# A change to a kernel

A Trainium2 kernel in raw Bass. Each change is traced through the code before it is run; then its result is given, and at the end why.

## The inputs

From the reference program:

~~~python
D_MODEL = 1024
BATCH = 1
SEQ = 256
DEPTH = 1
CHUNK = 64
D_MIX = D_MODEL
CONV_WIDTH = D_MIX // 2
CONV_GROUPS = 8
CONV_K = 3
HGRN_WIDTH = D_MIX - CONV_WIDTH
HGRN_HEADS = 4
HGRN_DK = HGRN_WIDTH // HGRN_HEADS
HGRN_DV = HGRN_WIDTH // HGRN_HEADS
N_PROJ_SLOTS = 7
PROJ_WIDTH = 3 * CONV_WIDTH + 4 * HGRN_WIDTH
MEM_LEN = 256
XATTN_HEADS = 4
XATTN_HEAD_DIM = D_MODEL // XATTN_HEADS
N_GROUPS = 4
EXPERTS_PER_GROUP = 4
N_EXPERTS = N_GROUPS * EXPERTS_PER_GROUP
TOPK_IN_GROUP = 2
D_EXPERT = D_MODEL // 2
EPS = 1e-6
D_RNN = 1344
LRU_BLOCKS = 4
LRU_BLOCK_W = D_RNN // LRU_BLOCKS
CONV_W = 4
LRU_C = 8.0
N_HEADS = 16
HEAD_DIM = 64
N_KV_GROUPS = 4
HEADS_PER_GROUP = N_HEADS // N_KV_GROUPS
CMP_BLOCK = 32
CMP_STRIDE = 16
SEL_BLOCK = 64
N_SELECT = 16
WINDOW = 512
PHI_HIDDEN = 256
Q_BLOCK = 32
SEL_FORCED = 1e4
NEG_INF = -1e30
REL_BUCKETS = 32
REL_MAX_DIST = 128
D_FF = 4 * D_MODEL
NORM_EPS = 1e-6
Q_W = N_HEADS * HEAD_DIM
KV_W = N_KV_GROUPS * HEAD_DIM
def setup_inputs(seed=0):
    out = dict(first_inputs(seed))
    for name, value in second_inputs(seed + 1).items():
        if name != "x":
            out[name + "_2"] = value
    return out
def setup_inputs(seed=0):
    import zlib
    import numpy as np
    out = dict(_drawn_inputs(seed))
    spreads = {}
    factors = {'hgrn_norm': 3.069,
     'xattn_norm': 8.0,
     'mem_norm': 8.0,
     'b_group': 59.445,
     'b_expert': 24.98,
     'gate_a_b_2': 8.0,
     'gate_x_b_2': 5.295,
     'phi_k_pe_2': 8.0,
     'phi_v_pe_2': 3.624,
     'q_norm_2': 8.0,
     'kc_norm_2': 8.0,
     'ks_norm_2': 8.0,
     'kw_norm_2': 8.0,
     'ffn_norm': 5.204}
    for name, (base, spread) in spreads.items():
        noise = np.random.default_rng([zlib.crc32(name.encode()), seed]).standard_normal(out[name].shape)
        drawn = base * np.exp(spread * noise) if base else spread * noise
        out[name] = __import__('jax').numpy.asarray(drawn.astype(out[name].dtype))
    for name, factor in factors.items():
        out[name] = (out[name] * factor).astype(out[name].dtype)
    return out
~~~

## The kernel

This version passes the check below. Parts that the changes do not touch are left out, as marked.

~~~python
from contextlib import ExitStack
import numpy as np
import concourse.bass as bass
from concourse import mybir
F32 = mybir.dt.float32
F32R = mybir.dt.float32r
ALU = mybir.AluOpType
ACT = mybir.ActivationFunctionType
AX = mybir.AxisListType
EPS = 1e-6
SLOT = 2048
RING = 4
# ... lines 13 to 17 left out
STEPS = 14
# ... lines 19 to 38 left out
SOURCE = {key: (place, expert, u) for name in ("gate", "up", "down") for x in range(STEPS) for key, place, expert, u in units_of(name, x)}
MIX_OUT = (2, 3, 0, 1)
def unit_plan():
    p = []
    def add(name, js, parts=128, n=2048):
        for j in js:
            p.append(((name, j), parts, n))
    for t in ("hf", "hq", "hi", "k", "v", "hg", "cc", "cx", "cb"):
        add(t, range(4 if t in ("k", "v") else 2))
# ... lines 48 to 50 left out
    for x in range(STEPS + 1):
        for name in ("gate", "up"):
            if x < STEPS:
                add(name, [key[1] for key, _, _, _ in units_of(name, x)])
        if x > 0:
# ... lines 56 to 64 stand in the diff
    add("out2", range(4))
    add("min", range(2))
    for j in range(1, 8):
# ... lines 68 to 74 left out
CST = [("ident", 128), ("ones", 128), ("nh", 16), ("rev", 128), ("sel", 143), ("scan", 256), ("bdiag", 128),
# ... lines 76 to 85 left out
def spans(table):
    out, at = {}, 0
# ... lines 88 to 91 left out
class Two:
    def __init__(self, f, r):
        self.f, self.r = f, r
    def re(self, how, **k):
        return Two(self.f.rearrange(how, **k), self.r.rearrange(how, **k))
# ... lines 97 to 103 left out
        self.n += 1
        return self.n
SEMS = """l_x0 l_x1 l_c l_cb l_s l_sb l_m l_f l_b l_t l_i l_o l_g w0 w1 w2 w3 w4 w5 w6 w7 w8 w_hi w_lo w_lo0 w_used pe_done c_dve c_act c_pool
# ... lines 107 to 120 stand in the diff
FILL_KV = [("k", j, c) for j in range(4) for c in range(2)] + [("v", 2 * j + u, i) for j in range(2) for u in range(2) for i in range(2)]
FILL_MIX = [(t, j, c) for t in ("hg", "cc", "cx", "cb") for j in range(2) for c in range(2)]
def build(nc, x, mem, cst, sml, bcon, fng, moe, weights, table, out):
    plan = unit_plan()
    at = {key: n for n, (key, _, _) in enumerate(plan)}
    offset_of, end = {}, 0
    for key, parts, w in stored():
        offset_of[key] = end
        end += parts * w
# ... lines 130 to 136 stand in the diff
    last = {}
    for n in range(len(plan)):
        allowed = range(RING + 5) if n in extra else range(RING)
        slot = min(allowed, key=lambda a: (last.get(a, -1), a))
        slots.append(slot)
        before.append(last.get(slot))
# ... lines 143 to 145 left out
    with ExitStack() as ctx:
# ... lines 147 to 151 left out
        def at_word(a, n, parts=128):
            names[0] += 1
            t = [nc.alloc_sbuf_tensor_at(f"{c}{names[0]}", [128, n], d, offset=base + 4 * a) for c, d in (("f", F32), ("r", F32R))]
            return Two(t[0][0:parts, :], t[1][0:parts, :])
# ... lines 156 to 168 left out
        XT = place(2048).re("p (c t) -> p c t", c=8)
        XH = place(2048).re("p (c t) -> p c t", c=8)
# ... lines 171 to 173 left out
        area0 = top[0]
        banks = [ctx.enter_context(nc.psum_tensor(f"bank{i}", [128, 512], F32)) for i in range(8)]
# ... lines 176 to 179 left out
        ident = C("ident")
# ... lines 181 to 258 left out
        ge, oh, pick, o1, o2 = (ex4[:, n] for n in range(5))
# ... lines 260 to 262 left out
        ogi = nc.alloc_sbuf_tensor_at("ogi", [128, 4], mybir.dt.int32, offset=base + 4 * (area0 + area_at[0]))
        room(4)
        HG, HD = ([room(512) for _ in range(2)] for _ in range(2))
        HT_, HTH = ([room2(512).re("p (c s) -> p c s", c=4) for _ in range(2)] for _ in range(2))
        YE, YEH = (room2(1024).re("p (h f) -> p h f", h=2) for _ in range(2))
        area_at[0] = 0
# ... lines 269 to 275 stand in the diff
        later_at = area_at[0]
        XR, XRH = (room2(2048).re("p (c t) -> p c t", c=8) for _ in range(2))
        sqv = XR.f.rearrange("p c t -> p (c t)")
# ... lines 279 to 285 left out
        QK = room(3072)
        QKv = QK.rearrange("p (i h d) -> p i h d", i=2, h=24)
        VS = room(1024).rearrange("p (i s f) -> p i s f", i=2, s=2)
# ... lines 289 to 295 stand in the diff
        PC = PCC[:, 0:1024].rearrange("p (i h c) -> p i h c", i=2, h=16)
# ... lines 297 to 303 stand in the diff
        KDv = KDD.rearrange("p (i s g u d) -> p i s g u d", i=2, s=2, g=4, u=2)
        pe_ = S("pe").rearrange("p (b i) -> p b i", b=2)
        w2 = S("w2").rearrange("p (b f d) -> p b f d", b=2, f=2)
# ... lines 307 to 311 left out
        YB = XNP.re("p (c t) -> p c t", c=8)
        Pb = [QK[:, 768 * a:768 * a + 768] for a in range(4)]
        PTb = [KCN.rearrange("p g u d -> p (g u d)")[:, 0:768], BLP.f[:, 0:768], BLP.f[:, 768:1536], HRP[:, 0:768]]
# ... lines 315 to 327 left out
        rows = [[[small(1) for _ in range(6)] for _ in range(2)] for _ in range(6)]
# ... lines 329 to 336 left out
        SUMS = [0, 4, 8, 12, 16, 24]
        SCALES = [0, 2, 4, 6, 8, 12]
        ORDER = (0, 2, 1, 3)
# ... lines 340 to 347 left out
        bank_at, full = {}, {}
        def high_of(n):
            _, parts, w = plan[n]
            k = number[n] % HIGH
            return highs[0:parts, k * SLOT:k * SLOT + w]
        def slot_of(n):
            _, parts, w = plan[n]
            if slots[n] >= RING:
                return spare[slots[n] - RING][0:parts, 0:w]
            return ring[0:parts, slots[n] * SLOT:slots[n] * SLOT + w]
        def landed(n):
            return s[f"w{slots[n]}"], 16 * (1 + slots[:n].count(slots[n]))
# ... lines 360 to 373 left out
        def _(e):
# ... lines 375 to 377 left out
            begun, ended = set(), set()
# ... lines 379 to 381 left out
            def take(key):
                order = [b for b in rotation[0]]
                while order[rotation[1] % len(order)] in begun:
                    rotation[1] += 1
                b = order[rotation[1] % len(order)]
                rotation[1] += 1
                bank_at[key] = b
                if b in freed:
                    e.wait_ge(s[freed[b][0]], freed[b][1])
                return b
            def mm3(o, lh, ll, rh, rl, start, stop):
                e.matmul(o, lh.r, rh.r, start=start, stop=False)
                e.matmul(o, lh.r, rl.r, start=False, stop=False)
                return e.matmul(o, ll.r, rh.r, start=False, stop=stop)
# ... lines 396 to 439 left out
            def proj_turned(name, q, src, evac):
# ... lines 441 to 448 left out
                wh, wl = high_of(n).re("p (k f) -> p k f", k=8), slot_of(n).re("p (k f) -> p k f", k=8)
# ... lines 450 to 461 left out
            def proj_t(name, j, c, nk, M, src, evac):
                key = (name, j)
                n = at[key]
                let_go()
                if c == 0:
                    b = take(key)
                    begun.add(b)
                    e.wait_ge(s["w_lo"], number[n] + 1)
                b = bank_at[key]
                wh, wl = high_of(n).re("p (k f) -> p k f", k=nk), slot_of(n).re("p (k f) -> p k f", k=nk)
                o = banks[b][0:M, c * 256:c * 256 + 256]
                for k in range(nk):
                    m = mm3(o, wh[:, k, c * M:(c + 1) * M], wl[:, k, c * M:(c + 1) * M], src[1][:, k, :], src[0][:, k, :],
                            k == 0, k == nk - 1)
                if c == 1:
                    m.then_inc(s["w_used"], 1)
                    ended.add(b)
                    freed[b] = (evac, READ_AT[key] if evac in ("ev_a", "ev_d") else j + 1)
            def proj_r(name, j0, u, i, src):
# ... lines 481 to 488 left out
                wh, wl = high_of(n).re("p (k f) -> p k f", k=4), slot_of(n).re("p (k f) -> p k f", k=4)
# ... lines 490 to 525 left out
            def add_back(call, keys, lhs, q=None):
                bs = [take(("add", call, a)) for a in range(4)]
                nk = 2 * len(keys)
                for ui, key in enumerate(keys):
                    n = at[key]
                    e.wait_ge(s["w_lo"], number[n] + 1)
                    wh, wl = high_of(n).re("p (k f) -> p k f", k=2), slot_of(n).re("p (k f) -> p k f", k=2)
# ... lines 533 to 551 left out
            XTT = (XT, XH)
# ... lines 553 to 778 left out
            def tile_in(name, x):
# ... lines 780 to 782 left out
                if x not in PAIRED:
                    for key, _, _, u in units_of(name, x):
# ... lines 785 to 789 left out
                        wh, wl = high_of(n).re("p (k f) -> p k f", k=4), slot_of(n).re("p (k f) -> p k f", k=4)
                        for b, (y, t) in zip(bs, parts):
                            for kk in range(4):
                                if key == ("gate", 0) and y == 0 and kk == 2:
                                    e.wait_ge(s["w_lo"], number[n] + 1)
                                if name == "gate" and y == 0:
                                    e.wait_ge(s["xg_l"], 4 * u + kk + 1)
# ... lines 797 to 800 left out
                        m.then_inc(s["w_used"], 1)
                else:
                    e.wait_ge(s["xg_f"], 2)
                    units = units_of(name, x)
                    for u in range(2):
                        ns = [at[key] for key, _, _, half in units if half == u]
                        for n in ns:
                            e.wait_ge(*landed(n))
                        ws = [slot_of(n).f.rearrange("p (k f) -> p k f", k=4) for n in ns]
                        for kk in range(4):
                            k = 4 * u + kk
                            for a in range(2):
                                m = e.matmul(banks[bs[0]][64 * a:64 * a + 64, :], XG4[:, k, :], ws[a][:, kk, :], start=k == 0, stop=k == 7,
                                             skip_group_check=True)
                                if kk == 3:
                                    m.then_inc(s["w_used"], 1)
                ended.update(bs)
                let_go()
            def turn_hidden(x):
                for y, _ in parts_of(x):
                    b = take(("th", y))
                    e.wait_ge(s["ev_d"], READ_AT["hid", y])
# ... lines 823 to 826 left out
            def tile_out(x, between=None):
                parts, units = parts_of(x), units_of("down", x)
                for y, t in parts:
# ... lines 830 to 832 left out
                    if x not in PAIRED:
                        e.wait_ge(s["ht_l"], hidden_lows(y))
                    else:
                        e.wait_ge(s["ht_h"], y + 1)
                for u in range(2):
                    if x not in PAIRED:
                        n = at[units[u][0]]
                        e.wait_ge(s["w_lo"], number[n] + 1)
                        wh, wl = high_of(n).re("p (k f) -> p k f", k=2), slot_of(n).re("p (k f) -> p k f", k=2)
# ... lines 842 to 851 left out
                        m.then_inc(s["w_used"], 1)
                    else:
                        (y, t), = parts
                        ns = [at[key] for key, _, _, half in units if half == u]
                        for n in ns:
                            e.wait_ge(*landed(n))
                        ws = [slot_of(n).f.rearrange("p (k f) -> p k f", k=2) for n in ns]
                        for a in range(2):
                            f = slice(a * 512, (a + 1) * 512)
                            for kk in range(2):
                                k = 2 * u + kk
                                for half in range(2):
# ... lines 864 to 866 left out
                                    if a == 1 and kk == 1:
                                        m.then_inc(s["w_used"], 1)
# ... lines 869 to 881 left out
            def scatter(t):
                ended.update(bank_at["dn", t, a] for a in range(2))
                let_go()
                for h in range(2):
                    for i in range(2):
                        a = 2 * i + h
                        b = take(("add", 2 + t, a))
                        e.wait_ge(s["pt"], t + 1)
                        e.wait_ge(s["y_l"], 2 * t + h + 1)
# ... lines 891 to 901 left out
            e.wait_ge(s["cmb"], 1)
# ... lines 903 to 924 left out
            for c in range(2):
                proj_t("kcvc", 1, c, 8, 128, XRR, "ev_d")
            for name in ("ksvs", "kwvw", "q2a", "q2b"):
                if name == "kwvw":
# ... lines 929 to 931 left out
                    freed[b] = ("bi_t", 1)
                if name == "q2a":
                    wait_turn(5)
                for u in range(2):
                    for i in range(2):
                        proj_r(name, 0, u, i, XTT if name in ("q2a", "q2b") else XRR)
# ... lines 938 to 974 stand in the diff
                m = e.transpose(banks[b][:, i * 48:(i + 1) * 48], GNT[0:48, i * 128:(i + 1) * 128], ident[0:48, 0:48])
# ... lines 976 to 982 stand in the diff
                        m = e.matmul(banks[b][0:15, p * 256 + g * 64:p * 256 + (g + 1) * 64], HT[:, p, f, g * 15:(g + 1) * 15], w2[:, p, f, :],
                                     start=f == 0, stop=f == 1)
            full["kc"] = done(m)
            freed[b] = ("kc_v", 1)
            for c in range(4):
                b = take(("qt", c))
                e.wait_ge(s["qn"], 2)
                for j in range(2):
                    for i in range(2):
                        m = e.transpose(banks[b][:, (2 * j + i) * 128:(2 * j + i + 1) * 128],
                                        QKv[:, i, 4 * c + 2 * j:4 * c + 2 * j + 2, :].rearrange("p h d -> p (h d)"), ident)
# ... lines 994 to 1109 left out
            def lru(bk):
                n = at["lru", bk]
                let_go()
                e.wait_ge(s["w_lo"], number[n] + 1)
                e.wait_ge(s["xc"], bk + 1)
                wh, wl = (v.re("p (x k f) -> p x k f", x=2, k=3) for v in (high_of(n), slot_of(n)))
# ... lines 1116 to 1130 left out
            def proj_a(jc):
# ... lines 1132 to 1136 left out
                wh, wl = high_of(n).re("p (k f) -> p k f", k=12), slot_of(n).re("p (k f) -> p k f", k=12)
# ... lines 1138 to 1169 left out
            def mlp_out(j):
                e.wait_ge(s["z"], 2 * j + 2)
                for u in range(2):
                    n = at["mout", 2 * j + u]
                    e.wait_ge(s["w_lo"], number[n] + 1)
                    wh, wl = high_of(n).re("p (k f) -> p k f", k=2), slot_of(n).re("p (k f) -> p k f", k=2)
# ... lines 1176 to 1193 left out
        def _(e):
            own = Chain(s["c_act"])
            reads = [0]
            def read_out(key, instruction):
                reads[0] += 1
                assert READ_AT[key] == reads[0], key
                instruction.then_inc(s["ev_a"], 1)
            def high(n):
                if n < len(plan) and split[n]:
                    e.wait_ge(*landed(n))
                    if number[n] >= HIGH:
                        e.wait_ge(s["w_used"], split_unit[number[n] - HIGH] + 1)
                    e.activation(high_of(n).r, slot_of(n).f, ACT.Copy).then_inc(s["w_hi"], 1)
            def ahead(key):
                high(at[key] + 2)
            def square(r, src, a, n=0):
                i, hf = a // 2, a % 2
                number = SUMS[r] + (ORDER.index(a) + 4 * n if r == 4 else ORDER.index(a) if r in (2, 3, 5) else a)
# ... lines 1212 to 1231 left out
            def wait_unit(key):
                e.wait_ge(s["w_used"], at[key] + 1)
# ... lines 1234 to 1329 left out
            def high_of_half(i):
                e.wait_ge(s["yb0"], i + 1)
                e.activation(ORH[half(i)].r, OR[half(i)].f, ACT.Copy).then_inc(s["yb_h"], 1)
# ... lines 1333 to 1335 left out
            e.activation(KDT, banks[bank_at["kdt"]][:, :], ACT.Copy).then_inc(s["kdt"], 1)
# ... lines 1337 to 1355 left out
            def weights_of(h):
                e.wait_ge(s["xs_mx"], h + 1)
# ... lines 1358 to 1361 left out
                m.then_inc(s["xs_e"], 1)
            def turned_shares(h):
                e.wait_ge(s["pe_done"], full["xt", h])
                e.activation(PT[:, :, h, :], banks[bank_at["xt", h]][:, :].rearrange("p (m t) -> p m t", m=2), ACT.Copy).then_inc(s["xt_a"], 1)
# ... lines 1366 to 1376 left out
            for h in range(4):
                e.wait_ge(s["pe_done"], full["xo", h])
                e.activation(OT[pair(h)].f, banks[bank_at["xo", h]][:, :].rearrange("p (c t) -> p c t", c=2), ACT.Copy).then_inc(s["xo_c"], 1)
                e.wait_ge(s["xo_c"], h + 1)
                e.activation(OTH[pair(h)].r, OT[pair(h)].f, ACT.Copy).then_inc(s["xo_h"], 1)
            for j in range(2):
                ahead(("o", j))
            def rows_high(a):
                f = (slice(None), a // 2, slice(512 * (a % 2), 512 * (a % 2) + 512))
                e.activation(XMH.r[f], X[f], ACT.Copy).then_inc(s["xn_h"], 1)
# ... lines 1387 to 1393 left out
            e.activation(XT[tile_cut(1, 0)].f, banks[bank_at["turn", 3, 1]][:, :].rearrange("p (j t) -> p j t", j=4), ACT.Copy).then_inc(s["n_ea"], 1)
# ... lines 1395 to 1401 left out
            def gathered(c):
                e.wait_ge(s["pe_done"], full["xg", c])
                e.activation(XGH.r[:, c, :], banks[bank_at["xg", c]][:, :], ACT.Copy, scale=S("g_ffn")[:, c:c + 1]).then_inc(s["xg_h"], 1)
            def hidden_high(x):
                for y, _ in parts_of(x):
# ... lines 1407 to 1410 left out
                    e.activation(dst, banks[bank_at["th", y]][:, :].rearrange("p (c s) -> p c s", c=4), ACT.Copy).then_inc(s["ht_h"], 1)
            def outcome_high(t):
                if t:
                    e.wait_ge(s["pe_done"], full["add", 1 + t, 3])
                for h in range(2):
# ... lines 1416 to 1419 left out
                    e.activation(YEH.r[:, h, :], banks[bank_at["dn", t, h]][:, :], ACT.Copy).then_inc(s["y_h"], 1)
            def gates(x):
                for y, t in parts_of(x):
# ... lines 1423 to 1426 left out
                    e.wait_ge(s["pt"], t + 1)
                    if y >= 2:
                        e.wait_ge(s["ev_d"], READ_AT["hid", y - 2])
                    read_out(("silu", y), e.activation(HG[y % 2], banks[bank_at["gate", y]][:, :], ACT.Silu, scale=CW[t][:, 4:5]))
            def first_gate_high(part):
                n, f = at["gate", 0], slice(1024 * part, 1024 * part + 1024)
                if part == 0:
                    e.wait_ge(s["w_used"], split_unit[number[n] - HIGH] + 1)
                    e.wait_ge(s["g_w"], 16)
                else:
                    e.wait_ge(*landed(n))
                e.activation(high_of(n)[:, f].r, slot_of(n)[:, f].f, ACT.Copy).then_inc(s["w_hi0" if part == 0 else "w_hi"], 1)
# ... lines 1439 to 1465 left out
            high_and_square(4, 4, OUT2 - 1)
            ahead(("kcvc", 0))
            for a in ORDER:
# ... lines 1469 to 1477 stand in the diff
            ahead(("ksvs", 1))
            for name in ("ksvs", "kwvw", "q2a", "q2b"):
# ... lines 1480 to 1493 stand in the diff
                    else:
                        wait_unit((name, 1))
                    o = banks[bank_at[name, 0, i]][:, :]
                    if name in ("ksvs", "kwvw"):
                        w = int(name == "kwvw")
                        e.wait_ge(s["ev_d"], READ_AT["kcvc", 0])
                        e.activation(QKv[:, i, 16 + 4 * w:20 + 4 * w, :], o[:, 0:256].rearrange("p (g d) -> p g d", g=4), ACT.Copy, scale=rcol[:, i:i + 1])
                        m = e.activation(VS[:, i, w, :], o[:, 256:512], ACT.Copy, scale=rcol[:, i:i + 1])
                    else:
# ... lines 1503 to 1509 stand in the diff
            for i in range(2):
# ... lines 1511 to 1531 stand in the diff
            b = bank_at["kc"]
            for h in range(4):
                e.activation(VC[32 * h:32 * h + 15, :, :], banks[b][0:15, 256:512].rearrange("p (g d) -> p g d", g=4), ACT.Copy)
            e.activation(KCN[0:15, :, 0, :], banks[b][0:15, 0:256].rearrange("p (g d) -> p g d", g=4), ACT.Copy).then_inc(s["kc_v"], 1)
            ahead(("ug", 3))
            gelu_out(3)
            for sg in range(4):
                e.wait_ge(s["pe_done"], full["kt", sg])
                e.activation(KT[:, sg // 2, 2 * (sg % 2):2 * (sg % 2) + 2, :], banks[bank_at["kt", sg]][:, :].rearrange("p (j t) -> p j t", j=2),
                             ACT.Copy, scale=S("kn")[:, sg // 2:sg // 2 + 1]).then_inc(s["kt"], 1)
            ahead(("ug", 4))
# ... lines 1543 to 1547 left out
            for gh in range(2):
                e.wait_ge(s["pe_done"], full["pct", gh])
                e.activation(PCT[:, 2 * gh:2 * gh + 2, :], banks[bank_at["pct", gh]][:, :].rearrange("p (j t) -> p j t", j=2), ACT.Copy).then_inc(s["pct"], 1)
            def turned_p(g):
# ... lines 1552 to 1554 left out
                e.activation(PTb[g % 4][:, 0:256], banks[bank_at["at0", g // 2]][:, 256 * (g % 2):256 * (g % 2) + 256], ACT.Copy).then_inc(s["at_ta"], 1)
                e.wait_ge(s["pe_done"], full["at1", g])
                e.activation(PTb[g % 4][:, 256:768], banks[bank_at["at1", g]][:, :], ACT.Copy).then_inc(s["at_ta"], 1)
# ... lines 1558 to 1571 left out
            def conv_high(bk):
# ... lines 1573 to 1577 left out
                e.activation(XCH[bk % 2].r, XC[of_block(bk)], ACT.Copy).then_inc(s["xc_h"], 1)
            def yb_high(j):
                e.wait_ge(s["at_y"], 2 * j + 2)
                e.activation(YBH[pair(j)].r, YB[pair(j)].f, ACT.Copy).then_inc(s["yb2_h"], 1)
            for p in range(10):
# ... lines 1583 to 1594 left out
                if p >= 2:
                    e.wait_ge(s["pe_done"], full["ao", 2 * p - 3])
                    e.activation(YB.f[:, p - 2, :], banks[bank_at["ao", p - 2]][:, 256:512], ACT.Copy).then_inc(s["at_y"], 1)
# ... lines 1598 to 1607 left out
            def lru_gates(bk):
                R, I, _, _ = lv[bk % 2]
# ... lines 1610 to 1620 left out
            def lru_tanh(bk):
                R, _, T, _ = lv[bk % 2]
# ... lines 1623 to 1635 left out
            def lru_root(bk):
                M = lv[bk % 2][3]
                e.wait_ge(s["lr_m"], bk + 1)
                e.activation(M, M, ACT.Sqrt, scale=-1.0).then_inc(s["lr_sq"], 1)
            def lru_high(bk):
# ... lines 1641 to 1643 left out
                e.activation(GEH[of_block(bk)].r, GE[of_block(bk)].f, ACT.Copy).then_inc(s["gy_h"], 1)
# ... lines 1645 to 1721 left out
        def _(e):
# ... lines 1723 to 1726 left out
            def read_out(key, instruction):
                reads[0] += 1
                assert READ_AT[key] == reads[0], key
                instruction.then_inc(s["ev_d"], 1)
            def low(n):
                if n < len(plan) and split[n]:
                    e.wait_ge(s["w_hi"], number[n] + 1)
                    e.tensor_tensor(slot_of(n).r, slot_of(n).f, high_of(n).r.bitcast(F32), ALU.subtract).then_inc(s["w_lo"], 1)
            def ahead(key):
                low(at[key] + 2)
            def wait_unit(key):
                e.wait_ge(s["w_used"], at[key] + 1)
            def low_of(value, value_high):
                return e.tensor_tensor(value.r, value.f, value_high.r.bitcast(F32), ALU.subtract)
# ... lines 1741 to 1756 left out
                e.tensor_tensor(dst[pair(p)].f, dst[pair(p)].f, banks[bank_at["row", q]][:, 0:256].unsqueeze(1).to_broadcast([128, 2, 256]),
                                ALU.mult).then_inc(s["n_mu"], 1)
# ... lines 1759 to 2045 left out
                e.scalar_tensor_tensor(out=xmx[:, a], in0=xmx[:, a], scalar=-1.0, in1=xsc, op0=ALU.mult, op1=ALU.mult).then_inc(s["xs_mx"], 1)
# ... lines 2047 to 2123 left out
                e.tensor_tensor(O5[:, :, 0:4], o1, o2, ALU.add).then_inc(s["cmb"], 1)
# ... lines 2125 to 2142 left out
                e.tensor_copy(ogi[:, :], order).then_inc(s["og"], 1)
# ... lines 2144 to 2160 left out
            def turned(t):
                b = bank_at["pt", t]
                e.wait_ge(s["pe_done"], full["pt", t])
# ... lines 2164 to 2170 left out
                e.tensor_copy(CW[t], banks[b][:, 256:261]).then_inc(s["pt"], 1)
            def hidden(x):
                for y, t in parts_of(x):
# ... lines 2174 to 2177 left out
                    e.wait_ge(s["ev_a"], READ_AT["silu", y])
                    e.wait_ge(s["pt"], t + 1)
# ... lines 2180 to 2185 left out
            def hidden_low(x):
                for y, _ in () if x in PAIRED else parts_of(x):
                    e.wait_ge(s["ht_h"], y + 1)
                    e.tensor_tensor(HT_[y % 2].r, banks[bank_at["th", y]][:, :].rearrange("p (c s) -> p c s", c=4), HTH[y % 2].r.bitcast(F32),
                                    ALU.subtract).then_inc(s["ht_l"], 1)
            def outcome_low(g):
                for h in range(2):
                    e.wait_ge(s["y_h"], 2 * g + h + 1)
                    e.tensor_tensor(YE.r[:, h, :], banks[bank_at["dn", g, h]][:, :], YEH.r[:, h, :].bitcast(F32), ALU.subtract).then_inc(s["y_l"], 1)
# ... lines 2195 to 2199 left out
                    e.tensor_tensor(xs, banks[bank_at["add", 2 + g, a]][:, :], xs, ALU.add).then_inc(s["x_add"], 1)
            def rows_low(n, a):
                f = (slice(None), a // 2, slice(512 * (a % 2), 512 * (a % 2) + 512))
                e.wait_ge(s["xn_h"], n + 1)
                e.tensor_tensor(XM.r[f], X[f], XMH.r[f].bitcast(F32), ALU.subtract).then_inc(s["xn_l"], 1)
            def strips_out(i):
                e.wait_ge(s["pe_done"], full["rl", i])
                e.tensor_copy(LT[:, i * 128:(i + 1) * 128], banks[bank_at["rl", i]][:, 0:128]).then_inc(s["n_er"], 1)
# ... lines 2208 to 2289 left out
            def scaled_unit(p):
                wait_unit(("kcvc", p))
                o = KDD[:, 512 * p:512 * p + 512].rearrange("p (j t) -> p j t", j=2)
                read_out(("kcvc", p), e.tensor_tensor(o, banks[bank_at["kcvc", p]][:, :].rearrange("p (j t) -> p j t", j=2),
                                                      SCR.unsqueeze(1).to_broadcast([128, 2, 256]), ALU.mult))
            def blocks(p):
                e.wait_ge(s["ev_d"], READ_AT["kcvc", p])
                o = KDD[:, 512 * p:512 * p + 512].rearrange("p (j t) -> p j t", j=2)
                for g in range(4):
                    for par in range(2):
                        lo, hi = 64 * (g % 2), 64 * par
                        src, dst = o[lo:lo + 64, g // 2, :], BL[p].f[hi:hi + 64, :, g, :]
                        for half in range(2):
# ... lines 2303 to 2312 stand in the diff
            ahead(("kcvc", 1))
            e.wait_ge(s["pe_done"], full["row", 4])
            e.tensor_copy(rcol, banks[bank_at["row", 4]][:, 256:258])
            after(own(e.tensor_copy(SCR, banks[bank_at["row", 4]][:, 0:256])))
# ... lines 2317 to 2323 left out
            e.tensor_tensor(PCC[0:16, 1024:1536], banks[bank_at["bi"]][0:16, :], PCC[0:16, 512:1024], ALU.add).then_inc(s["bi_t"], 1)
            ahead(("kwvw", 0))
            blocks(0)
            for name in ("kwvw", "q2a", "q2b"):
                if name != "kwvw":
                    ahead((name, 0))
# ... lines 2330 to 2365 stand in the diff
            e.wait_ge(s["kc_v"], 1)
            after(own(e.tensor_tensor(kq, kr, kr, ALU.mult)))
# ... lines 2368 to 2372 left out
            for c in range(4):
                e.wait_ge(s["pe_done"], full["qt", c])
                e.tensor_scalar(QT[:, 2 * c:2 * c + 2, :], banks[bank_at["qt", c]][:, :].rearrange("p (j t) -> p j t", j=2), S("qn"), 0.125,
                                ALU.mult, ALU.mult).then_inc(s["qt"], 1)
            ahead(("ug", 3))
# ... lines 2378 to 2381 left out
            e.wait_ge(s["bc_z"], 1)
# ... lines 2383 to 2395 left out
            e.wait_ge(s["gn"], 1)
# ... lines 2397 to 2410 left out
            def convolve(j):
                e.wait_ge(s["ev_a"], READ_AT["ur", j])
# ... lines 2413 to 2423 left out
            def yb_low(j):
                e.wait_ge(s["yb2_h"], j + 1)
                low_of(YB[pair(j)], YBH[pair(j)]).then_inc(s["yb2"], 1)
# ... lines 2427 to 2451 left out
            def lru_square(bk):
                R, _, T, M = lv[bk % 2]
# ... lines 2454 to 2456 left out
            def lru_scan(bk):
                R, I, T, _ = lv[bk % 2]
# ... lines 2459 to 2462 left out
            def lru_low(bk):
                e.wait_ge(s["gy_h"], bk + 1)
                low_of(GE[of_block(bk)], GEH[of_block(bk)]).then_inc(s["gy"], 1)
            def gated_b(j):
                wait_unit(("pb", j))
                e.wait_ge(s["ev_a"], READ_AT["gb", j])
# ... lines 2469 to 2511 left out
                e.scalar_tensor_tensor(out=gate_a(j).f, in0=gate_a(j).f, scalar=1.0, in1=banks[bank_at["pa", j]][:, :].rearrange("p (c t) -> p c t", c=2),
                                       op0=ALU.add, op1=ALU.mult).then_inc(s["ga_o"], 1)
# ... lines 2514 to 2547 left out
        def _(e):
# ... lines 2549 to 2611 left out
            def lru_scaled(bk, k):
                _, I, _, M = lv[bk % 2]
# ... lines 2614 to 2634 left out
        def _(e):
# ... lines 2636 to 2638 left out
            for n, (key, parts, w) in enumerate(plan):
# ... lines 2640 to 2644 left out
                if before[n] is not None:
                    e.wait_ge(s["w_used"], before[n] + 1)
                name, j = key
                if key in SOURCE:
                    place_, expert, u = SOURCE[key]
                    if key == ("gate", 0):
                        e.wait_ge(s["og"], 1)
# ... lines 2652 to 2659 left out
                if key == ("gate", 0):
                    e.dma_start(slot_of(n)[:, 0:w // 2].f, src[:, 0:w // 2]).then_inc(s["g_w"], 16)
                    e.dma_start(slot_of(n)[:, w // 2:w].f, src[:, w // 2:w]).then_inc(s[f"w{slots[n]}"], 16)
                else:
                    e.dma_start(slot_of(n).f, src).then_inc(s[f"w{slots[n]}"], 16)
def constants():
    at, n = spans(CST)
# ... lines 2667 to 2690 left out
def kernel(**inputs):
# ... lines 2692 to 2695 left out
    I = {k: _np.asarray(v) for k, v in inputs.items()}
    f32 = _np.float32
    def rows(w, n0, n1, k0=0, k1=None, parts=128):
        w = w[k0:k1, n0:n1]
        return w.reshape(-1, parts, w.shape[1]).transpose(1, 0, 2)
# ... lines 2701 to 2703 left out
    at = 0
# ... lines 2705 to 2710 left out
    def unit(key):
# ... lines 2712 to 2725 left out
        if name in ("gate", "up"):
            return rows(I["w_" + name][0][j // 2], 0, 512, (j % 2) * 512, (j % 2) * 512 + 512)
        if name == "down":
            return rows(I["w_down"][0][j // 2], 0, 1024, (j % 2) * 256, (j % 2) * 256 + 256)
        if name == "kcvc":
            return halves(w_in2, cuts["kc"], j)
        if name in ("ksvs", "kwvw", "q2a", "q2b"):
            c = {"ksvs": cuts["ks"], "kwvw": cuts["kw"], "q2a": cuts["q"], "q2b": cuts["q"] + 512}[name]
            return rows(w_in2, c, c + 512, j * 512, j * 512 + 512)
        if name in ("ur", "ug"):
            return halves(w_in2, cuts[name], j, 224)
        if name in ("ga", "gb"):
            return halves(w_in2, cuts[name], j)
# ... lines 2739 to 2745 stand in the diff
            return halves(I["proj_b_2"][0], 0, j)
        return halves(I["w_mlp_in_2"][0], 0, j)
    weights = _np.concatenate([_np.ascontiguousarray(unit(key)).reshape(-1) for key, _, _ in stored()])
# ... lines 2749 to 2755 left out
    for name, key in (("g_mix", "mix_norm"), ("g_xa", "xattn_norm"), ("g_mem", "mem_norm"), ("g_ffn", "ffn_norm"),
                      ("g_mix2", "norm_mix_2"), ("g_mlp", "norm_mlp_2")):
# ... lines 2758 to 2774 left out
    put("qn", _np.tile(I["q_norm_2"][0], 2)[:, None])
# ... lines 2776 to 2797 left out
~~~

## The check

Each version is built for the chip and then run in the instruction-level simulator with its race detector on. The run must end, and the outputs must be finite and agree with the reference within bounds. A version can fail by a data race, a semaphore race, a deadlock, NaN or inf, wrong values, a read of memory that it has not written, or a refusal by the build. The simulator fills memory that was never written with NaN and refuses most reads of bytes that still belong to an earlier tile.

## Change 1, to the kernel above

~~~diff
--- before.py
+++ after.py
@@ -56,9 +56,10 @@
             add("down", [key[1] for key, _, _, _ in units_of("down", x - 1)])
     for t in ("kcvc", "ksvs", "kwvw", "q2a", "q2b"):
         add(t, range(2))
-    add("ug", range(2), n=1792)
-    add("w1", range(4))
-    add("ug", range(2, 6), n=1792)
+    add("w1", range(2))
+    add("ug", range(1), n=1792)
+    add("w1", range(2, 4))
+    add("ug", range(1, 6), n=1792)
     for name, j in ATT_FILL + RNN:
         parts, n = {"ur": (128, 1792), "lru": (112, 2016), "pa": (112, 1536)}.get(name, (128, 2048))
         add(name, [j], parts, n)
@@ -107,14 +108,14 @@
 n_sq n_rs n_dg n_ev n_mu n_hi n_lo sw_hi sw sv_d sv_a sp ev_a ev_d x_add xf x4
 hg_f hg_k hg_ln hg_b hg_eb hg_kd0 hg_kd1 hg_kd kdt hs_d hs_e hs_k hs_q hs_w hs_sm
 ya_h ya hs_s os_q os_v os_r os_s os_o yb0 yb_h yb
-xs_mx xs_e xs_p xt_a xt_d xo_c xo_h xo n_er n_ea g_w r_bi cmb oh pa og xn_h xn_l xg_h xg_l xg_f pt ht_h ht_l y_h y_l bi_t bc_z bl_f bl_h bl gn_c gn hr_q hr_r qn
+xs_mx xs_e xs_p xt_a xt_d xo_c xo_h xo n_er n_ea g_w r_bi cmb oh pa og xn_h xn_l xg_h xg_l xg_f pt ht_h ht_l y_h y_l bi_t bc_z bl gn_c gn hr_q hr_r qn
 ht kc_v kc_m kc_p qt kt kct cs_ev cs_m cs_e pc_z pc pct
 at_ev at_mx at_e at_rv at_sc at_ta at_y yb2_h yb2 xc_h xc cv lr_g lr_a lr_m lr_sq lr_u lr_s lr_gy lr_g3 gy_h gy
 warm w_hi0 gb_o ga_o mg mg_h mg2d z_r z z_h fin pad""".split()
 ACT_READS = ([("hf", 0), ("hf", 1), ("hq", 0), ("hq", 1), ("hi", 0), ("hi", 1)] + [("k", j) for j in range(4)]
              + [("v", j) for j in range(4)] + [("hg", 0), ("hg", 1), ("cc", 0), ("cc", 1)] + [("q", j) for j in range(4)]
              + [("silu", y) for y in range(PARTS)] + [(t, i) for t in ("ksvs", "kwvw", "q2a", "q2b") for i in range(2)]
-             + [("ug", 0), ("ug", 1), ("w1", 0), ("w1", 1)] + [("ug", j) for j in range(2, 6)]
+             + [("ug", 0), ("w1", 0), ("ug", 1)] + [("ug", j) for j in range(2, 6)]
              + ATT_FILL + [("gb", j) for j in range(4)] + [("min", j) for j in range(16)])
 DVE_READS = ([("cx", 0), ("cx", 1), ("cb", 0), ("cb", 1)] + [("hid", y) for y in range(PARTS)] + [("kcvc", 0), ("kcvc", 1)])
 READ_AT = {key: n + 1 for keys in (ACT_READS, DVE_READS) for n, key in enumerate(keys)}
@@ -130,7 +131,7 @@
     split, number = [], []
     for key, _, _ in plan:
         number.append(sum(split))
-        split.append(not (key in SOURCE and 8 <= key[1] < 16))
+        split.append(not (key in SOURCE and 8 <= key[1] < 16) and key[0] != "w1")
     split_unit = [n for n in range(len(plan)) if split[n]]
     slots, before = [], []
     extra = range(at["gate", 0], at["down", 31] + 1)
@@ -269,7 +270,6 @@
         XC = room(3072, 112).rearrange("p (c t) -> p c t", c=12)
         KDD = at_word(area0 + 1024, 2048).f
         SCR = KDD[:, 1024:1280]
-        BLH = at_word(area0 + 3072, 1920)
         U2s = [room(518, 112).rearrange("p (c t) -> p c t", c=2) for _ in range(2)]
         GA01 = room2(1024).re("p (c t) -> p c t", c=4)
         GE = room2(3072, 112).re("p (c t) -> p c t", c=12)
@@ -289,7 +289,6 @@
         VC = room(256).rearrange("p (g d) -> p g d", g=4)
         BLP = room2(1920)
         BL = [BLP[:, 960 * p:960 * p + 960].re("p (i g c) -> p i g c", i=16, g=4) for p in range(2)]
-        BLHs = [BLH[:, 960 * p:960 * p + 960].re("p (i g c) -> p i g c", i=16, g=4) for p in range(2)]
         GA23 = at_word(area0 + area_at[0], 1024).re("p (c t) -> p c t", c=4)
         GB = at_word(area0 + area_at[0] + 1024, 2048).f.rearrange("p (c t) -> p c t", c=8)
         PCC = room(2048)
@@ -297,7 +296,7 @@
         PCT = PCC[:, 1024:2048].rearrange("p (g t) -> p g t", g=4)
         GN = room(96).rearrange("p (i h x) -> p i h x", i=2, h=16)
         HRP = room(768)
-        HR, GNT = HRP[:, 0:512].rearrange("p (b f) -> p b f", b=2), HRP[:, 512:768]
+        HR, GNT = HRP[:, 0:256], HRP[:, 512:768]
         HT = room(240).rearrange("p (b f n) -> p b f n", b=2, f=2)
         KCT = room(60).rearrange("p (g c) -> p g c", g=4)
         KCN = room(1024).rearrange("p (g u d) -> p g u d", g=4, u=4)
@@ -938,37 +937,43 @@
                     if name == "ksvs" and u == 0:
                         scale_row(4)
                         scale_row(5)
+            hidden_kv = take(("w1", 0))
+            begun.add(hidden_kv)
+            def half_kv(u):
+                if u == 0:
+                    e.wait_ge(s["bl"], 2)
+                for p in range(2):
+                    e.wait_ge(*landed(at["w1", 2 * u + p]))
+                ws = [slot_of(at["w1", 2 * u + p]).f.rearrange("p (i f) -> p i f", i=8) for p in range(2)]
+                for ii in range(8):
+                    i = 8 * u + ii
+                    for p in range(2):
+                        m = e.matmul(banks[hidden_kv][64 * p:64 * p + 60, 0:256], BL[p].f[:, i, :, :].rearrange("p g c -> p (g c)"), ws[p][:, ii, :],
+                                     start=i == 0, stop=i == 15, skip_group_check=True)
+                        if ii == 7:
+                            m.then_inc(s["w_used"], 1)
+            half_kv(0)
             b = take("gn")
             for k in range(8):
                 m = mm3(banks[b][0:48, 0:256], WNH[:, 48 * k:48 * k + 48], WN[:, 48 * k:48 * k + 48], XH[:, k, :], XT[:, k, :], k == 0, k == 7)
             full["gn"] = done(m)
             freed[b] = ("gn_c", 1)
-            for j in range(2):
+            for c in range(2):
+                proj_t("ug", 0, c, 8, 112, XTT, "ev_a")
+            half_kv(1)
+            ended.add(hidden_kv)
+            freed[hidden_kv] = ("ev_a", READ_AT["w1", 0])
+            for j in (1, 2):
                 for c in range(2):
                     proj_t("ug", j, c, 8, 112, XTT, "ev_a")
             for p in range(2):
-                b = take(("w1", p))
-                if p == 0:
-                    e.wait_ge(s["bl"], 2)
-                for u in range(2):
-                    n = at["w1", 2 * p + u]
-                    e.wait_ge(s["w_lo"], number[n] + 1)
-                    wh, wl = high_of(n).re("p (i f) -> p i f", i=8), slot_of(n).re("p (i f) -> p i f", i=8)
-                    for ii in range(8):
-                        i = 8 * u + ii
-                        m = mm3(banks[b][0:60, 0:256], BLHs[p][:, i, :, :].re("p g c -> p (g c)"), BL[p][:, i, :, :].re("p g c -> p (g c)"),
-                                wh[:, ii, :], wl[:, ii, :], i == 0, i == 15)
-                    m.then_inc(s["w_used"], 1)
-                freed[b] = ("ev_a", READ_AT["w1", p])
-            for c in range(2):
-                proj_t("ug", 2, c, 8, 112, XTT, "ev_a")
-            b = take("ht")
-            e.wait_ge(s["ev_a"], READ_AT["w1", 1])
-            for p in range(2):
+                b = take(("ht", p))
+                e.wait_ge(s["ev_a"], READ_AT["w1", 0])
+                d = slice(64 * p, 64 * p + 60)
                 for f in range(2):
-                    m = e.transpose(banks[b][:, (2 * p + f) * 60:(2 * p + f + 1) * 60], HR[0:60, p, f * 128:(f + 1) * 128], ident[0:60, 0:60])
-            full["ht"] = done(m)
-            freed[b] = ("ht", 1)
+                    m = e.transpose(banks[b][:, f * 60:(f + 1) * 60], HR[d, f * 128:(f + 1) * 128], ident[d, d])
+                full["ht", p] = done(m)
+                freed[b] = ("ht", p + 1)
             b = take("gnt")
             e.wait_ge(s["gn_c"], 1)
             for i in range(2):
@@ -976,7 +981,7 @@
             full["gnt"] = done(m)
             freed[b] = ("gn", 1)
             b = take("kc")
-            e.wait_ge(s["ht"], 1)
+            e.wait_ge(s["ht"], 2)
             for p in range(2):
                 for g in range(4):
                     for f in range(2):
@@ -1469,9 +1474,6 @@
                 e.wait_ge(s["xf"], ORDER.index(a) + 1)
                 square(4, XF, a, 1)
             e.dma_start(PCC[0:32, 0:1024], bcon).then_inc(s["l_b"], 16)
-            def block_high(p):
-                e.wait_ge(s["bl_f"], p + 1)
-                e.activation(BLH[:, 960 * p:960 * p + 960].r, BLP[:, 960 * p:960 * p + 960].f, ACT.Copy).then_inc(s["bl_h"], 1)
             ahead(("kcvc", 1))
             ahead(("ksvs", 0))
             turn_high(5)
@@ -1480,14 +1482,14 @@
                 if name != "ksvs":
                     ahead((name, 0))
                     ahead((name, 1))
-                if name in ("q2a", "q2b"):
-                    block_high(int(name == "q2b"))
                 if name == "kwvw":
                     e.wait_ge(s["bi_t"], 1)
                     e.dma_start(table.ap(), PCC[0:16, 1024:1536]).then_inc(s["l_t"], 16)
                 if name == "q2a":
                     e.wait_ge(s["l_t"], 16)
                     e.dma_start(BI1, bass.AP(table, 128, [[1, 128], [512, 16], [1, 256]])).then_inc(s["l_i"], 16)
+                if name == "q2b":
+                    high(at["ug", 0])
                 for i in range(2):
                     if i == 0:
                         e.wait_ge(s["pe_done"], full[name, 0])
@@ -1503,7 +1505,6 @@
                         j = int(name == "q2b")
                         m = e.activation(QKv[:, i, 8 * j:8 * j + 8, :], o.rearrange("p (g d) -> p g d", g=8), ACT.Copy)
                     read_out((name, i), m)
-            ahead(("ug", 0))
             e.wait_ge(s["pe_done"], full["gn"])
             e.activation(GNT[0:48, :], banks[bank_at["gn"]][0:48, 0:256], ACT.Copy).then_inc(s["gn_c"], 1)
             e.wait_ge(s["ev_a"], READ_AT["q2b", 1])
@@ -1511,21 +1512,23 @@
                 if i == 1:
                     e.wait_ge(s["hr_r"], 1)
                 e.activation(sqv[:, 0:1536], QK[:, i * 1536:(i + 1) * 1536], ACT.Square).then_inc(s["hr_q"], 1)
-            ahead(("ug", 1))
             e.wait_ge(s["hr_r"], 3)
             e.activation(hr, hr, ACT.Sqrt).then_inc(s["hr_q"], 1)
+            high(at["ug", 1])
             def gelu_out(j):
                 wait_unit(("ug", j))
                 read_out(("ug", j), e.activation(GE.f[pair(j)], banks[bank_at["ug", j]][0:112, :].rearrange("p (j t) -> p j t", j=2), ACT.Gelu_apprx_tanh))
             gelu_out(0)
+            wait_unit(("w1", 3))
+            for p in range(2):
+                d = slice(64 * p, 64 * p + 60)
+                m = e.activation(HR[d, :], banks[bank_at["w1", 0]][d, 0:256], ACT.Gelu_apprx_tanh)
+            read_out(("w1", 0), m)
+            high(at["ug", 2])
             gelu_out(1)
-            for p in range(2):
-                ahead(("w1", 2 * p))
-                ahead(("w1", 2 * p + 1))
-                wait_unit(("w1", 2 * p + 1))
-                read_out(("w1", p), e.activation(HR[0:60, p, :], banks[bank_at["w1", p]][0:60, 0:256], ACT.Gelu_apprx_tanh))
-            ahead(("ug", 2))
+            high(at["ug", 3])
             gelu_out(2)
+            high(at["ug", 4])
             e.wait_ge(s["pe_done"], full["gnt"])
             e.activation(GN.rearrange("p i h x -> p (i h x)"), banks[bank_at["gnt"]][:, 0:96], ACT.Sigmoid).then_inc(s["gn"], 1)
             e.wait_ge(s["pe_done"], full["kc"])
@@ -2303,10 +2306,7 @@
                             w = src[:, 16 * half:16 * half + 240].rearrange("p (c i) -> p i c", i=16)
                             i8 = slice(8 * half, 8 * half + 8)
                             m = e.tensor_tensor(dst[:, i8, :], w[:, 1 - par:16:2, :], pe_[hi:hi + 64, p, i8].unsqueeze(2).to_broadcast([64, 8, 15]), ALU.add)
-                m.then_inc(s["bl_f"], 1)
-            def block_low(p):
-                e.wait_ge(s["bl_h"], p + 1)
-                low_of(BLP[:, 960 * p:960 * p + 960], BLH[:, 960 * p:960 * p + 960]).then_inc(s["bl"], 1)
+                m.then_inc(s["bl"], 1)
             for q in (4, 5):
                 for i in range(2):
                     diagonal(q, i)
@@ -2330,36 +2330,34 @@
                 ahead((name, 1))
                 if name == "q2a":
                     blocks(1)
-                    block_low(1)
                 if name == "kwvw":
                     e.wait_ge(s["n_rs"], SCALES[4] + 4)
                     for a in range(4):
                         cols = (slice(None), a // 2, slice((a % 2) * 512, (a % 2 + 1) * 512))
                         e.wait_ge(s["xf"], ORDER.index(a) + 1)
                         e.tensor_scalar(X[cols], XF[cols], rows[4][a // 2][4], None, ALU.mult).then_inc(s["x4"], 1)
-                    block_low(0)
-            ahead(("ug", 0))
+            low(at["ug", 0])
             for i in range(2):
                 e.wait_ge(s["hr_q"], i + 1)
                 e.tensor_reduce(hs[:, 24 * i:24 * i + 24], sqv[:, 0:1536].rearrange("p (h d) -> p h d", h=24), AX.X, ALU.add).then_inc(s["hr_r"], 1)
             e.wait_ge(s["hr_r"], 2)
             after(own(e.tensor_scalar(hs, hs, 1.0 / 64, EPS, ALU.mult, ALU.add)))
             e.reciprocal(hr, hs).then_inc(s["hr_r"], 1)
-            ahead(("ug", 1))
             e.wait_ge(s["hr_q"], 3)
             for i in range(2):
                 if i == 1:
-                    ahead(("w1", 0))
+                    low(at["ug", 1])
                 e.tensor_tensor(QKv[:, i, 0:16, :], QKv[:, i, 0:16, :], hr[:, 24 * i:24 * i + 16].unsqueeze(2).to_broadcast([128, 16, 64]), ALU.mult)
                 for u in range(2):
                     m = e.tensor_tensor(KDv[:, i, :, :, u, :].rearrange("p s g d -> p (s g) d"), QKv[:, i, 16:24, :],
                                         hr[:, 24 * i + 16:24 * i + 24].unsqueeze(2).to_broadcast([128, 8, 64]), ALU.mult)
                 m.then_inc(s["qn"], 1)
-            for u in range(1, 4):
-                ahead(("w1", u))
-            ahead(("ug", 2))
-            e.wait_ge(s["pe_done"], full["ht"])
-            e.tensor_copy(HT.rearrange("p b f n -> p (b f n)"), banks[bank_at["ht"]][:, 0:240]).then_inc(s["ht"], 1)
+            low(at["ug", 2])
+            low(at["ug", 3])
+            low(at["ug", 4])
+            for p in range(2):
+                e.wait_ge(s["pe_done"], full["ht", p])
+                e.tensor_copy(HT[:, p].rearrange("p f n -> p (f n)"), banks[bank_at["ht", p]][:, 0:120]).then_inc(s["ht"], 1)
             e.memset(U2s[0][:, :, 0:3], 0.0)
             e.memset(U2s[1][:, :, 0:3], 0.0).then_inc(s["pad"], 1)
             kr, kq = KCN[0:15, :, 0, :], KCN[0:15, :, 3, :]
@@ -2739,7 +2737,7 @@
         if name == "lru":
             return _np.stack([rows(I["gate_a_w_2"][0][j], 0, 336, parts=112), rows(I["gate_x_w_2"][0][j], 0, 336, parts=112)], axis=1)
         if name == "w1":
-            return rows(I["phi_v_w1_2" if j // 2 else "phi_k_w1_2"][0], 0, 256)[:, ::-1][:, 8 * (j % 2):8 * (j % 2) + 8]
+            return rows(I["phi_v_w1_2" if j % 2 else "phi_k_w1_2"][0], 0, 256)[:, ::-1][:, 8 * (j // 2):8 * (j // 2) + 8]
         if name == "pa":
             return halves(I["proj_a_2"][0], 0, j, 128, 112)
         if name == "pb":
~~~

### Trace

1. Hunks in diff order.
- Plan: w1 0, w1 1, ug0, w1 2, w1 3, ug1..ug5.
- SEMS: `bl_f` and `bl_h` go.
- ACT_READS: ug0, one ("w1", 0), ug1, ug2..5.
- `split` is false for w1.
- BLH and BLHs are deleted. HR becomes `HRP[:, 0:256]`.
- PE: `half_kv`, one bank `hidden_kv`, two "ht" banks, `ht` waited to 2.
- ACT: `block_high` goes; `high(at["ug", j])` replaces several `ahead` calls; two gelu activations on partitions 0:60 and 64:124.
- DVE: `blocks` increments `bl`; `block_low` goes; `low` calls for ug0..4; HT is copied in halves.
- Host: the w1 unit mapping.

2. Does the host layout match its use? PE takes unit `2 * u + p` with `i = 8 * u + ii`. The host gives phi_v when `j % 2`, and rows `8 * (j // 2)` onward. Unit 0 is k, i 0..7; unit 1 is v, i 0..7; unit 2 is k, i 8..15; unit 3 is v, i 8..15. Each is 8 x 256 = 2048 words, the planned width. They match.

3. Does PE release units in plan order? `w_used` is one counter and waits use `at[key] + 1`. In `half_kv(0)` at ii == 7, p=0 increments for w1 0, then p=1 for w1 1. Next `proj_t("ug", 0, ...)` increments at c == 1, then `half_kv(1)` does w1 2 and w1 3, then ug1 and ug2. That is the plan order. TensorE matmuls complete in program order, as the Trainium skill's TensorE page states, so the count n+1 implies unit n is consumed.

4. Do the high and low sequences stay gapless? ACT `ahead` is `high(at[key] + 2)`. For q2b 0 and q2b 1 this gives w1 0 and w1 1, which are not split: nothing is issued. Then come explicit ug0 (q2b trip), ug1, ug2, ug3, ug4, and the kept `ahead(("ug", 3))` gives ug5. DVE: q2b again gives nothing, then `low` of ug0, ug1, ug2, ug3, ug4, then `ahead(("ug", 3))` gives ug5. Each split unit occurs once and in `number` order, so `w_hi` and `w_lo` counts hold.

5. Ring slots. Ten units precede w1 0 after the wider MoE range, so least-recent choice over four slots has become distance 4. w1 0 follows q2a 0; w1 1, q2a 1; ug0, q2b 0; w1 2, q2b 1; w1 3, w1 0; ug1, w1 1; ug2, ug0; ug3, w1 2; ug4, w1 3; ug5, ug1. Each DMA waits `w_used` for its predecessor, and PE waits `landed` for w1, so the next increment of that slot's semaphore cannot come before its reader. No ambiguity there.

6. Can the waits form a cycle? First trip: ACT `high(at["ug", 0])` precedes the ACT reads of q2b. It needs q2b 0 used; PE needs `w_lo` of q2b 0, made by the q2a-trip `ahead` calls on both engines, and banks freed by earlier ACT and DVE reads. It proceeds.
ACT then waits "gn"; PE first runs `half_kv(0)`, which needs `bl` 2 (DVE `blocks(1)` in its q2a trip) and w1 0, w1 1 landed. Nothing there waits on this ACT point.
Middle: DVE `low(ug0)` has its `w_hi`; then `hr_q`/`hr_r` alternate to 3. ACT does the square root, then `high(ug1)`, whose DMA needs w1 1 used, already issued. `gelu_out(0)` needs ug0; `wait_unit(("w1", 3))` needs `half_kv(1)`, whose units need q2b 1 and w1 0 used.
Last: `high(ug2)` needs ug0 used. `gelu_out(1)` needs PE on ug1, fed by DVE `low(ug1)` at i == 1, after `hr_q` 3. `high(ug3)`, `gelu_out(2)` and `high(ug4)` likewise need only earlier units. DVE reaches the "ht" copies after `low(ug4)`; PE issues both transposes after `ev_a` of w1, which is earlier. ACT waits `full["kc"]` only after that. HIGH is in left-out lines; for any HIGH of two or more, `split_unit[number - HIGH]` names an earlier unit already reached (ug4 with two waits ug2, which `gelu_out(2)` already passed).

7. Does the open accumulation in one bank corrupt? p=0 writes partitions 0:60 (quadrants 0, 1), p=1 64:124 (quadrants 2, 3). The zero region is bank by written quadrants, per the Trainium skill's PSUM page, so each `start=i == 0` clears only its own half. The two are column tiles of the same full row group, which may share a bank. Between the halves gn and ug0 take other banks, since `begun.add(hidden_kv)` makes `take` skip it. It is in `ended` only after `half_kv(1)`, and `freed` names READ_AT["w1", 0]. `let_go` itself is left out.

8. ACT reads the bank after `wait_unit(("w1", 3))`, released by the last p=1 matmul; p=0's came earlier in order. Could the bank be taken before both reads finish? `read_out` rides on the second activation, and ScalarE is a strict FIFO. Order in ACT_READS: ug0, w1, ug1 agrees with the calls, so the assert holds.

9. Are the operands legal? Activation in and out both start at partition 64 with 60 rows, inside 128. `HR[d, f * 128:...]` and `ident[d, d]` both start at row 64; the ident block 64:124 is diagonal, so it is an identity. Row tiles 0 and 64 writing one bank at once would be a hazard on the PSUM page. Here `take(("ht", p))` is called twice without freeing the first, so they fall in different banks unless the second take waits `ht` 1, which also orders them. Good.

10. HT: bank columns f*60 to (f+1)*60 are copied into `HT[:, p]` flattened as 120 columns. The kc matmul reads `HT[:, p, f, g*15:...]` after `ht` 2. Both halves are written. VectorE takes one PSUM source. Fine.

11. Removed BLH: which waits went with it? `block_high` waited `bl_f`, `block_low` waited `bl_h`. Consumers now read `BL[p].f` in F32, written by DVE `blocks` under the same name; `par`, `g` and `half` cover both partition halves and all 16 i. `bl` increments on the last op of each p, and PE waits 2. Later writers of BLP (PTb) are on ACT, which has passed the w1 3 wait. Weights come from `slot_of(n).f`, as DMA wrote them. Plain F32 products keep accuracy.

12. HR now touches 64:124 in columns 0:256, within the old HRP columns; GNT at 512:768 is untouched. KDD has the same DVE producers and readers, and ACT's `sqv` write still follows the kwvw unit waits.

13. Forecast. No fault was found. The riskiest new access is ACT's read of partitions 64:124 of the shared bank; `wait_unit(("w1", 3))` closes it. The remaining doubt is in the left-out `let_go`, HIGH and any further use of removed names. A pass is expected.

Verdict before the run: it passes the check (chance of passing: 85 in 100).

### Result

The version passed the check. It also gave the right result on a Trainium2 chip.

## Why change 1 passed

A near version failed with a data race:

~~~text
PsumBankConflict: PSUM bank conflict (core 0): PE WRITE(bank6) and the earlier PE WRITE(bank6) both use PSUM bank 6, partitions 0-31, and nothing orders them: the earlier instruction is PE instruction #3479 and engine PE is only synchronized with PE instructions through #3381. PSUM collision: two Tensor Engine matmuls from different row tiles (stationary operands at SBUF partitions 0 and 64, tiling mode 64x128) write the same PSUM bank quadrant (partitions 0-127 and 0-127) without ordering. The PE array runs different row tiles of one tiling mode concurrently; on trn2 this is NRT error 1004 (PSUM_COLLISION) at 4 or more fp32 columns per matmul and silently wrong sums at 1-2 columns.
[cut]
~~~

From that version to this one:

~~~diff
--- before.py
+++ after.py
@@ -967,12 +967,12 @@
                 for c in range(2):
                     proj_t("ug", j, c, 8, 112, XTT, "ev_a")
-            b = take("ht")
-            e.wait_ge(s["ev_a"], READ_AT["w1", 0])
             for p in range(2):
+                b = take(("ht", p))
+                e.wait_ge(s["ev_a"], READ_AT["w1", 0])
                 d = slice(64 * p, 64 * p + 60)
                 for f in range(2):
-                    m = e.transpose(banks[b][:, (2 * p + f) * 60:(2 * p + f + 1) * 60], HR[d, f * 128:(f + 1) * 128], ident[d, d])
-            full["ht"] = done(m)
-            freed[b] = ("ht", 1)
+                    m = e.transpose(banks[b][:, f * 60:(f + 1) * 60], HR[d, f * 128:(f + 1) * 128], ident[d, d])
+                full["ht", p] = done(m)
+                freed[b] = ("ht", p + 1)
             b = take("gnt")
             e.wait_ge(s["gn_c"], 1)
@@ -982,5 +982,5 @@
             freed[b] = ("gn", 1)
             b = take("kc")
-            e.wait_ge(s["ht"], 1)
+            e.wait_ge(s["ht"], 2)
             for p in range(2):
                 for g in range(4):
@@ -2356,6 +2356,7 @@
             low(at["ug", 3])
             low(at["ug", 4])
-            e.wait_ge(s["pe_done"], full["ht"])
-            e.tensor_copy(HT.rearrange("p b f n -> p (b f n)"), banks[bank_at["ht"]][:, 0:240]).then_inc(s["ht"], 1)
+            for p in range(2):
+                e.wait_ge(s["pe_done"], full["ht", p])
+                e.tensor_copy(HT[:, p].rearrange("p f n -> p (f n)"), banks[bank_at["ht", p]][:, 0:120]).then_inc(s["ht"], 1)
             e.memset(U2s[0][:, :, 0:3], 0.0)
             e.memset(U2s[1][:, :, 0:3], 0.0).then_inc(s["pad"], 1)
~~~

The place most easily broken is the pair of "ht" transposes. HR now keeps one half at partitions 0:60 and the other at 64:124, so `HR[d, ...]` and `ident[d, d]` start at partition 0 for p=0 and at 64 for p=1: two different row tiles. In the near version both wrote columns of one bank, `(2 * p + f) * 60`, after a single `take("ht")`. The message reports two PE writes to bank 6 from stationary operands at partitions 0 and 64, with nothing ordering them. It does not name the lines, but the diff does: only the transposes, their banks and the waits and copies that read them differ, and their 60-row operands with 128-partition outputs fit the mode 64x128 and the partitions 0-127.

The rule stands in the message and in the skill's PSUM page: different row tiles must not write one bank × quadrant at the same time, though their columns differ.

Here `b = take(("ht", p))` stands inside the loop. `take` advances `rotation[1]` after each choice, so p=1 gets another bank. DVE then copies 120 columns per half, and the kc matmul waits `ht` 2.

The shared `hidden_kv` bank is a different case: there both operands span 128 partitions and only the output moves, to 0:60 and 64:124, which are column tiles in separate quadrants. Each `start=i == 0` therefore clears only its own half.

The trace in hindsight. The deciding step is 9, which names row tiles 0 and 64 writing one bank as the hazard and closes it with the two `take(("ht", p))` calls; step 7 rightly treats the shared w1 bank as column tiles. The bank choice rests more simply on `rotation[1] += 1` in `take`. Steps 6 and 7 left HIGH and `let_go` open; the run settles that these, and any further use of the removed names, do no harm here. The last step ranked the ACT read of 64:124 as the riskiest; the near version shows that the transposes were.

To carry over. When a change packs two results into partitions 0:60 and 64:124, check every later transpose that takes its stationary operand from each half: the two are different row tiles, and in one tiling mode they must not write the same PSUM bank × quadrant without a wait or an explicit drain between them; here different PSUM banks serve.
